# A change to a kernel

A Trainium2 kernel in Tile for eight cores. Each change is traced through the code before it is run; then its result is given, and at the end why.

## The inputs

From the reference program:

~~~python
D_MODEL = 1024
BATCH = 1
SEQ = 2048
DEPTH = 1
MLA_HEADS = 4
MLA_NOPE = 128
MLA_ROPE = 64
MLA_V = 128
Q_LORA = D_MODEL // 4
KV_LORA = D_MODEL // 8
MLA_QK = MLA_NOPE + MLA_ROPE
MLA_WIDTH = MLA_HEADS * MLA_V
DIFF_HEADS = 4
DIFF_D = 64
DIFF_V = 2 * DIFF_D
DIFF_QK_WIDTH = DIFF_HEADS * 2 * DIFF_D
DIFF_WIDTH = DIFF_HEADS * DIFF_V
MIX_WIDTH = MLA_WIDTH + DIFF_WIDTH
IN_WIDTH = Q_LORA + KV_LORA + MLA_ROPE + 2 * DIFF_QK_WIDTH + DIFF_WIDTH
SPLITS = (Q_LORA, Q_LORA + KV_LORA, Q_LORA + KV_LORA + MLA_ROPE,
          Q_LORA + KV_LORA + MLA_ROPE + DIFF_QK_WIDTH,
          Q_LORA + KV_LORA + MLA_ROPE + 2 * DIFF_QK_WIDTH)
D_FF = 4 * D_MODEL
N_BUCKETS = 32
MAX_DISTANCE = 128
ROPE_THETA = 10000.0
EPS = 1e-6
Q_BLOCK = 128
kernel_name = "hybrid_mla_diffattn_encoder_layer"
_drawn_inputs = setup_float32
def setup_float32(seed: int = 0) -> dict:
    key = jax.random.key(0)
    ks = jax.random.split(key, 24)
    f32 = jnp.float32
    def w(k, shape, fan_in):
        return jax.random.normal(k, shape, f32) * fan_in ** -0.5
    def gain(k, shape):
        return 1.0 + 0.02 * jax.random.normal(k, shape, f32)
    L = DEPTH
    return {
        "x": jax.random.normal(ks[0], (BATCH, SEQ, D_MODEL), f32),
        "attn_norm_w": gain(ks[1], (L, D_MODEL)),
        "w_in": w(ks[2], (L, D_MODEL, IN_WIDTH), D_MODEL),
        "q_a_norm_w": gain(ks[3], (L, Q_LORA)),
        "w_uq": w(ks[4], (L, Q_LORA, MLA_HEADS * MLA_QK), Q_LORA),
        "kv_a_norm_w": gain(ks[5], (L, KV_LORA)),
        "w_ukv": w(ks[6], (L, KV_LORA, MLA_HEADS * (MLA_NOPE + MLA_V)), KV_LORA),
        "mla_q_norm_w": gain(ks[7], (L, MLA_QK)),
        "mla_k_norm_w": gain(ks[8], (L, MLA_QK)),
        "diff_q_norm_w": gain(ks[9], (L, DIFF_D)),
        "diff_k_norm_w": gain(ks[10], (L, DIFF_D)),
        "lambda_q1": 0.1 * jax.random.normal(ks[11], (L, DIFF_D), f32),
        "lambda_k1": 0.1 * jax.random.normal(ks[12], (L, DIFF_D), f32),
        "lambda_q2": 0.1 * jax.random.normal(ks[13], (L, DIFF_D), f32),
        "lambda_k2": 0.1 * jax.random.normal(ks[14], (L, DIFF_D), f32),
        "diff_out_norm_w": gain(ks[15], (L, DIFF_V)),
        "w_out": w(ks[16], (L, MIX_WIDTH, D_MODEL), MIX_WIDTH),
        "mlp_norm_w": gain(ks[17], (L, D_MODEL)),
        "w_up": w(ks[18], (L, D_MODEL, D_FF), D_MODEL),
        "w_down": w(ks[19], (L, D_FF, D_MODEL), D_FF),
        "rel_bias": 0.5 * jax.random.normal(ks[20], (N_BUCKETS, DIFF_HEADS), f32),
    }
def setup_float32(seed=0):
    import zlib
    import numpy as np
    out = dict(_drawn_inputs(seed))
    spreads = {}
    factors = {'q_a_norm_w': 8.0,
     'kv_a_norm_w': 8.0,
     'mla_q_norm_w': 8.0,
     'mla_k_norm_w': 8.0,
     'diff_q_norm_w': 4.787,
     'diff_k_norm_w': 4.698,
     'lambda_k2': 2.838,
     'diff_out_norm_w': 27.606,
     'mlp_norm_w': 9.249}
    for name, (base, spread) in spreads.items():
        noise = np.random.default_rng([zlib.crc32(name.encode()), seed]).standard_normal(out[name].shape)
        drawn = base * np.exp(spread * noise) if base else spread * noise
        out[name] = __import__('jax').numpy.asarray(drawn.astype(out[name].dtype))
    for name, factor in factors.items():
        out[name] = (out[name] * factor).astype(out[name].dtype)
    return out
def setup_inputs():
    return {k: jnp.asarray(v).astype(jnp.bfloat16) for k, v in setup_float32(0).items()}
~~~

## The kernel

This version passes the check below. Parts that the changes do not touch are left out, as marked.

~~~python
import math
import ml_dtypes
import numpy as np
import concourse.bass as bass
from concourse import mybir
from concourse.libnrt import PhysicalAddress
from concourse.replica_groups import get_dma_mask_from_physical, logical_to_physical_core_id
BF = mybir.dt.bfloat16
HF = mybir.dt.float16
F32 = mybir.dt.float32
AF = mybir.ActivationFunctionType
ALU = mybir.AluOpType
AX = mybir.AxisListType
EPS = 1e-6
ALL = [list(range(8))]
LAM_INIT = 0.2
WA = 640
WB = 896
NA = 8
NWARM = 8
ET = mybir.EngineType
DK, DV, DQ = 0, 256, 512
KN, KR, VV, QN, QR = 0, 256, 384, 640, 768
def input_shard_spec():
    return {"rel_bias": (None, ("core_a", "core_b"))}
def _bucket(rel):
    ret = np.where(rel > 0, 16, 0)
    n = np.abs(rel)
    large = 8 + (
        np.log(np.maximum(n, 1).astype(np.float32) / np.float32(8))
        / np.float32(math.log(16.0))
        * np.float32(8)
    ).astype(np.int32)
    large = np.minimum(large, 15)
    return ret + np.where(n < 8, n, large)
# ... lines 36 to 40 left out
    sel = np.zeros((8, 128, 2), np.float32)
# ... lines 42 to 65 left out
    oh = np.zeros((32, 512), np.float32)
    oh[_bucket(rel), np.arange(512)] = 1.0
# ... lines 68 to 76 left out
def kernel(tc, ins, outs):
# ... lines 78 to 88 left out
    out = outs[0][0]
    def bc(ap, shape, axis):
        return ap.unsqueeze(axis).to_broadcast(shape)
    rcm = tc.sbuf_pool(name="rcv", bufs=1, side="right")
    rcv = rcm.__enter__()
    with tc.sbuf_pool(name="pers", bufs=1) as pers, tc.tile_pool(
        name="dr", bufs=1, space=bass.MemoryType.DRAM
    ) as dr:
        ident = pers.tile([128, 128], BF, name="ident")
        identh = pers.tile([128, 128], HF, name="identh")
        eps = pers.tile([128, 1], F32, name="eps")
        nln64 = pers.tile([128, 1], F32, name="nln64")
        gT = pers.tile([128, 32], F32, name="gT")
        wq = pers.tile([128, 4], F32, name="wq")
        near = rcv.tile([128, 384], HF, name="near")
        corner = pers.tile([128, 2, 128], HF, name="corner")
        nlam = pers.tile([128, 1], F32, name="nlam")
        recvA = rcv.tile([128, 8, WA], HF, name="recvA")
        recvB = rcv.tile([128, 8, WB], HF, name="recvB")
        KD = [rcv.tile([128, 2, 2, 8, 64], HF, name=f"KD{m}") for m in range(2)]
        QD = [rcv.tile([128, 2, 8, 64], HF, name=f"QD{m}") for m in range(2)]
        QM = rcv.tile([128, 2, 8, 64], HF, name="QM")
        QRZ = [rcv.tile([128, 2, 8, 64], HF, name=f"QRZ{o}") for o in range(2)]
        mixT = [pers.tile([128, 2, 8, 64], HF, name=f"mixT{b}") for b in range(2)]
        xres = [pers.tile([128, 1024], BF, name=f"xres{b}") for b in range(2)]
        send2 = [rcv.tile([128, 8, 2, 64], HF, name=f"send2_{b}") for b in range(2)]
        recv2 = [pers.tile([128, 8, 2, 64], HF, name=f"recv2_{b}") for b in range(2)]
        p1m = tc.sbuf_pool(name="ph1", bufs=1)
        p1 = p1m.__enter__()
        pwm = tc.sbuf_pool(name="ph1w", bufs=2)
        pw = pwm.__enter__()
        with tc.psum_pool(name="ps1", bufs=1) as ps1:
            xt = [p1.tile([128, 1024], BF, name=f"xt{t}") for t in range(2)]
            win = p1.tile([128, 8, 1984], BF, name="win")
            w_in = ins["w_in"][0].rearrange("(k p) f -> p k f", p=128)
            rowsA = p1.tile([8, 128], BF, name="rowsA")
            rows = p1.tile([32, 128], BF, name="rows")
# ... lines 126 to 138 left out
            wukv = p1.tile([128, 1024], BF, name="wukv")
            nc.sync.dma_start(out=wukv[:], in_=ins["w_ukv"][0])
            wuq = p1.tile([128, 2, 768], BF, name="wuq")
            nc.sync.dma_start(out=wuq[:], in_=ins["w_uq"][0].rearrange("(k p) f -> p k f", p=128))
            cs = p1.tile([128, 2, 2, 32], F32, name="cs")
            kmask = p1.tile([128, 1024], BF, name="kmask")
            sel = p1.tile([128, 2], F32, name="sel")
            oh = p1.tile([32, 512], BF, name="oh")
            tab = p1.tile([32, 1], BF, name="tab")
            lr = p1.tile([128, 2], BF, name="lr")
            lv = p1.tile([128, 4, 64], BF, name="lv")
# ... lines 150 to 187 left out
            sendA = p1.tile([128, 8, WA], HF, name="sendA")
            sendB = p1.tile([128, 8, WB], HF, name="sendB")
            sA = sendA[:].rearrange("p (g h) f -> p g h f", h=2)
            sB = sendB[:].rearrange("p (g h) f -> p g h f", h=2)
            def gtile(name="gp"):
                return ps1.tile([128, 512], F32, name=name, tag="g", bufs=5)
            def ttile(name="tp"):
                return ps1.tile([128, 1024], HF, name=name, tag="t", bufs=3)
            def gains(lo, hi):
                tp = ps1.tile([128, 1024], BF, name="gtp", tag="t", bufs=3)
                if lo == 0:
                    nc.tensor.transpose(tp[:, 0:8], rowsA[:], ident[0:8, 0:8])
                else:
                    nc.tensor.transpose(tp[:, 0:32], rows[:], ident[0:32, 0:32])
                nc.vector.tensor_copy(out=gT[:, lo:hi], in_=tp[:, lo:hi])
# ... lines 203 to 205 left out
            warm = ps1.tile([128, 512], F32, name="warm", tag="g", bufs=5)
# ... lines 207 to 209 left out
            junk = p1.tile([128, 1024], BF, name="junk")
            xT = p1.tile([128, 8, 256], HF, name="xT")
            rts = [p1.tile([128, 2], F32, name=f"r{t}") for t in range(2)]
            xns = [p1.tile([128, 1024], HF, name=f"xn{t}") for t in range(2)]
# ... lines 214 to 231 left out
            def proj(t, lo, w):
                ps = gtile()
                for k in range(8):
                    nc.tensor.matmul(
                        ps[:, :w], xT[:, k, t * 128:(t + 1) * 128], win[:, k, lo:lo + w], start=(k == 0), stop=(k == 7)
                    )
                return ps
            def dnorm_gen(t, lo):
                ps = proj(t, lo, 512)
                yield
                sq = pw.tile([128, 512], F32, name="sq")
                nc.scalar.activation(out=sq[:], in_=ps[:], func=AF.Square)
                yield
                ss = pw.tile([128, 8], F32, name="ss")
# ... lines 246 to 250 left out
                nrm = pw.tile([128, 512], HF, name="nrm")
# ... lines 252 to 270 left out
            def dv_gen(t):
                ps = proj(t, 1472, 512)
                yield
                dst = sA[:, :, 0, DV + t * 128:DV + t * 128 + 128]
                nc.scalar.activation(out=dst, in_=ps[:].rearrange("p (g f) -> p g f", g=4), func=AF.Copy)
                yield
                nc.vector.tensor_copy(out=sA[:, :, 1, DV + (1 - t) * 128:DV + (1 - t) * 128 + 128], in_=dst)
            def late_gains():
                gains(8, 32)
                nc.vector.tensor_tensor(out=wq[:, 0:1], in0=gT[:, 19:20], in1=gT[:, 20:21], op=ALU.mult)
                nc.vector.tensor_tensor(out=wq[:, 1:2], in0=gT[:, 21:22], in1=gT[:, 22:23], op=ALU.mult)
                nc.vector.tensor_tensor(out=wq[:, 2:3], in0=gT[:, 23:24], in1=gT[:, 24:25], op=ALU.mult)
                nc.vector.tensor_scalar(out=wq[:, 3:4], in0=gT[:, 25:26], scalar1=1.0 - LAM_INIT, scalar2=None, op0=ALU.mult)
                yield
            ckT = p1.tile([128, 2, 384], HF, name="ckT")
            kr32 = [p1.tile([128, 64], F32, name=f"kr32_{t}") for t in range(2)]
            krr = [p1.tile([128, 64], F32, name=f"krr_{t}") for t in range(2)]
            sk = [p1.tile([128, 3], F32, name=f"sk_{t}") for t in range(2)]
            def rope(dst, src, t, n):
                c = cs[:, t, 0, :].unsqueeze(1).unsqueeze(1).to_broadcast([128, n, 2, 32])
                s_ = cs[:, t, 1, :].unsqueeze(1).unsqueeze(1).to_broadcast([128, n, 2, 32])
                a = pw.tile([128, 4, 2, 32], F32, name="ropea")
                b = pw.tile([128, 4, 2, 32], F32, name="ropeb")
                nc.gpsimd.tensor_tensor(out=a[:, :n], in0=src, in1=c, op=ALU.mult)
                nc.gpsimd.tensor_tensor(out=b[:, :n], in0=src, in1=s_, op=ALU.mult)
                nc.gpsimd.tensor_tensor(out=dst[:, :, 0, :], in0=a[:, :n, 0, :], in1=b[:, :n, 1, :], op=ALU.subtract)
                nc.gpsimd.tensor_tensor(out=dst[:, :, 1, :], in0=a[:, :n, 1, :], in1=b[:, :n, 0, :], op=ALU.add)
            def run(gens, width=3, lag=2):
                todo, act, n = list(gens), [], 0
                while todo or act:
                    if todo and len(act) < width and n % lag == 0:
                        act.append(todo.pop(0))
                    for ge in list(act):
                        if next(ge, "end") == "end":
                            act.remove(ge)
                    n += 1
            def c_gen(t):
                ps = proj(t, 0, 448)
                yield
                st = sk[t]
                nc.scalar.activation(out=junk[:, 0:256], in_=ps[:, 0:256], func=AF.Square, scale=1.0 / 16, accum_out=st[:, 0:1])
                nc.scalar.activation(out=junk[:, 256:384], in_=ps[:, 256:384], func=AF.Square, scale=128.0 ** -0.5, accum_out=st[:, 1:2])
                nc.vector.tensor_copy(out=kr32[t][:], in_=ps[:, 384:448])
                yield
                f = pw.tile([128, 2], F32, name="fck")
                nc.scalar.activation(out=f[:], in_=st[:, 0:2], func=AF.Ln, bias=eps[:])
                nc.scalar.activation(out=f[:], in_=f[:], func=AF.Exp, scale=-0.5)
                nc.scalar.activation(out=junk[:, 384:448], in_=kr32[t][:], func=AF.Square, accum_out=st[:, 2:3])
                rope(krr[t][:].rearrange("p (n a b) -> p n a b", n=1, a=2), kr32[t][:].rearrange("p (n a b) -> p n a b", n=1, a=2), t, 1)
                yield
                ckn = pw.tile([128, 384], HF, name="ckn")
                nc.vector.tensor_scalar(out=ckn[:, 256:384], in0=ps[:, 256:384], scalar1=f[:, 1:2], scalar2=None, op0=ALU.mult)
                nc.vector.tensor_scalar(out=ckn[:, 0:256], in0=ps[:, 0:256], scalar1=f[:, 0:1], scalar2=None, op0=ALU.mult)
                yield
                tp = ttile()
                for cc_ in range(3):
                    nc.tensor.transpose(tp[:, cc_ * 128:(cc_ + 1) * 128], ckn[:, cc_ * 128:(cc_ + 1) * 128], identh[:])
                yield
                nc.vector.tensor_tensor(
                    out=ckT[:, t, :].rearrange("p (c i) -> p c i", c=3),
# ... lines 331 to 333 left out
                )
            run([dnorm_gen(0, 960), dnorm_gen(1, 960), dnorm_gen(0, 448), dnorm_gen(1, 448), c_gen(0), late_gains(), c_gen(1), dv_gen(0), dv_gen(1)], width=9, lag=1)
            with tc.collective(replica_groups=ALL, shared_outs=[recvA[:]], sems=1, stream="xa") as cc:
                (s,) = cc.sems
                cc.remote_dma_broadcast_einops(recvA[:], sendA[:], remote_sem=s, rearrange="R p S f -> S p R f")
                cc.wait_inc(s, 16, acquire=[recvA[:]])
            lrf = p1.tile([128, 4], F32, name="lrf")
            nc.vector.tensor_copy(out=lrf[:, 0:2], in_=lr[:])
            nc.vector.tensor_tensor(out=lrf[:, 2:3], in0=lrf[:, 0:1], in1=lrf[:, 1:2], op=ALU.subtract)
            nc.vector.scalar_tensor_tensor(out=lrf[:, 3:4], in0=lrf[:, 2:3], scalar=sel[:, 0:1], in1=lrf[:, 1:2], op0=ALU.mult, op1=ALU.add)
            for m, pr in ((0, slice(64, 72)), (1, slice(0, 64))):
                nc.vector.tensor_scalar(out=KD[m][pr, 0].rearrange("p a b c -> p (a b c)"), in0=kmask[pr, :], scalar1=lrf[pr, 2:3], scalar2=8.0, op0=ALU.mult, op1=ALU.mult)
            tb = p1.tile([32, 128], BF, name="tb")
            nc.vector.tensor_copy(out=tb[:], in_=tab[:].to_broadcast([32, 128]))
            ps = gtile()
            nc.tensor.matmul(ps[:], tb[:], oh[:], start=True, stop=True)
            vrep = p1.tile([128, 512], HF, name="vrep")
            nc.vector.tensor_scalar(out=vrep[:], in0=ps[:], scalar1=lrf[:, 3:4], scalar2=8.0, op0=ALU.subtract, op1=ALU.mult)
            scr = dr.tile([128 * 512], HF, name="scr")
            nc.sync.dma_start(out=scr[:].rearrange("(p f) -> p f", p=128), in_=vrep[:])
            nc.sync.dma_start(
                out=near[:], in_=scr[127:127 + 128 * 511].rearrange("(p f) -> p f", f=511)[:, 0:384]
            )
            lp = p1.tile([128, 2, 64], F32, name="lp")
            nc.vector.tensor_tensor(out=lp[:], in0=lv[:, 0:4:2, :], in1=lv[:, 1:4:2, :], op=ALU.mult)
            l2 = p1.tile([128, 2], F32, name="l2")
            nc.vector.tensor_reduce(out=l2[:], in_=lp[:], axis=AX.X, op=ALU.add)
            nc.scalar.activation(out=l2[:], in_=l2[:], func=AF.Exp)
            nc.vector.tensor_scalar(out=nlam[:], in0=l2[:, 1:2], scalar1=l2[:, 0:1], scalar2=-LAM_INIT, op0=ALU.subtract, op1=ALU.add)
        acm = tc.sbuf_pool(name="att", bufs=2, side="right")
        ap_ = acm.__enter__()
        with tc.psum_pool(name="psA", bufs=1) as psa:
            wp = mp = mb = None
            wmp, mmp = tc.sbuf_pool(name="wts", bufs=1), tc.sbuf_pool(name="mlp", bufs=1)
            def load_weights():
                nonlocal wp, mp
# ... lines 370 to 373 left out
                wo = wp.tile([128, 8, 1024], BF, name="wo")
                wup = wp.tile([128, 8, 4096], BF, name="wup")
                wdnA = wp.tile([128, NA, 1024], BF, name="wdnA")
                nc.sync.dma_start(out=wo[:], in_=ins["w_out"][0].rearrange("(k p) f -> p k f", p=128))
                wu_v = ins["w_up"][0].rearrange("(k p) f -> p k f", p=128)
                for c in range(8):
                    nc.sync.dma_start(out=wup[:, :, c * 512:(c + 1) * 512], in_=wu_v[:, :, c * 512:(c + 1) * 512])
                for c in range(NA // 4):
                    nc.sync.dma_start(out=wdnA[:, c * 4:(c + 1) * 4, :], in_=wd_v[:, c * 4:(c + 1) * 4, :])
                return wo, wup, wdnA
            wd_v = ins["w_down"][0].rearrange("(k p) f -> p k f", p=128)
            def stile(name="S"):
                return psa.tile([128, 2, 512], F32, name=name, tag="S", bufs=3)
            def ttile2(dt):
                return psa.tile([128, 1024], dt, name="tp2", tag="t", bufs=1)
            def emit_S(u, o):
                kind, t, m = u["kind"], u["t"], u["m"]
                j, blk = t % 4, t // 4
                s = stile()
                u["S"].append(s)
                rs = slice(2 * j, 2 * j + 2)
                if kind == 0:
                    for b in range(2):
                        nc.tensor.matmul(
                            s[:, b, :],
                            QM[:, blk, rs, :],
                            recvB[:, :, KN + o * 128 + b * 64:KN + o * 128 + b * 64 + 64],
                            start=True,
                            stop=False,
                        )
                    for b in range(2):
                        nc.tensor.matmul(
                            s[:, b, :], QRZ[o][:, blk, rs, :], recvB[:, :, KR + b * 64:KR + b * 64 + 64], start=False, stop=True
                        )
                else:
                    adds = [[], []]
                    if o == 0:
                        lo, hi = max(0, t * 128 - 128), min(1024, t * 128 + 256)
                        for b in range(2):
                            a0, a1 = max(lo, b * 512), min(hi, b * 512 + 512)
                            if a0 < a1:
                                off = a0 - (t * 128 - 128)
                                adds[b].append((a0 - b * 512, a1 - b * 512, near[:, off:off + a1 - a0]))
                    elif t == 0:
                        adds[1].append((384, 512, corner[:, 0, :]))
                    elif t == 7:
                        adds[0].append((0, 128, corner[:, 1, :]))
                    pr = slice(0, 72) if m == 0 else slice(0, 128)
                    for b in range(2):
                        nc.tensor.matmul(
                            s[:, b, :], QD[m][pr, blk, rs, :], KD[m][pr, o, b], start=True, stop=(not adds[b])
                        )
                    for b in range(2):
                        for n, (a0, a1, src) in enumerate(adds[b]):
                            nc.tensor.matmul(s[:, b, a0:a1], identh[:], src, start=False, stop=True)
                nc.vector.tensor_reduce(out=u["mx"][:, o:o + 1], in_=s[:], axis=AX.XY, op=ALU.max)
            def emit_nm(u):
                sc = u["sc"]
                nc.vector.tensor_scalar(
                    out=u["mx"][:, 2:3], in0=u["mx"][:, 0:1], scalar1=u["mx"][:, 1:2], scalar2=-sc, op0=ALU.max, op1=ALU.mult
                )
            def emit_exp(u, o):
                nc.scalar.activation(
                    out=u["P"][:, o].transpose([0, 2, 1, 3]),
                    in_=u["S"][o][:].rearrange("p b (r i) -> p b r i", r=8),
                    func=AF.Exp,
                    scale=u["sc"],
                    bias=u["mx"][:, 2:3],
                    accum_out=u["st"][:, u["m"], o:o + 1],
                )
            def recvA_copies():
                for o in range(2):
                    for m in range(2):
                        pr = slice(64 * m, 64 * m + 64)
                        src = recvA[pr, :, DK + o * 128:DK + o * 128 + 128].rearrange("p r (b i) -> p b r i", b=2)
                        qsrc = recvA[pr, :, DQ:DQ + 128].rearrange("p r (b i) -> p b r i", b=2)
                        if o == 0:
                            nc.vector.tensor_copy(out=KD[m][pr, o], in_=src)
                            nc.scalar.activation(out=QD[m][pr], in_=qsrc, func=AF.Copy)
                        else:
                            nc.vector.tensor_copy(out=KD[m][pr, o], in_=src)
            def tbank(t):
                if t == 0:
                    return ttile2(HF)
                return psa.tile([128, 512], F32, name="tO", tag="O", bufs=1)[:].bitcast(HF)
            def kv_gen(t):
                knn = pw.tile([128, 512], HF, name="knn")
                krn = pw.tile([128, 4, 2, 64], HF, name="krn")
                ssk = pw.tile([128, 4], F32, name="ssk")
                ps = stile("kvp")
                for hp in range(2):
                    nc.tensor.matmul(ps[:, hp, :], ckT[:, t, 256:384], wukv[:, hp * 512:(hp + 1) * 512], start=True, stop=True)
                v4 = ps[:].rearrange("p h (a b) -> p (h a) b", a=2)
                yield
                sq = pw.tile([128, 4, 128], F32, name="sq")
                nc.scalar.activation(out=sq[:], in_=v4[:, :, 0:128], func=AF.Square)
                yield
                nc.vector.tensor_reduce(out=ssk[:], in_=sq[:], axis=AX.X, op=ALU.add)
                nc.vector.tensor_scalar(out=ssk[:], in0=ssk[:], scalar1=sk[t][:, 2:3], scalar2=1.0 / 192, op0=ALU.add, op1=ALU.mult)
                nc.scalar.activation(out=sB[:, :, 0, VV + t * 128:VV + t * 128 + 128], in_=v4[:, :, 128:256], func=AF.Copy)
                yield
                nc.scalar.activation(out=ssk[:], in_=ssk[:], func=AF.Ln, bias=eps[:])
                nc.scalar.activation(out=ssk[:], in_=ssk[:], func=AF.Exp, scale=-0.5)
                yield
                nc.vector.tensor_tensor(
                    out=knn[:].rearrange("p (a b) -> p a b", a=4), in0=v4[:, :, 0:128], in1=bc(ssk[:], [128, 4, 128], 2), op=ALU.mult
                )
                for d in range(2):
                    nc.gpsimd.tensor_tensor(
                        out=krn[:, :, d, :],
                        in0=krr[t][:].unsqueeze(1).to_broadcast([128, 4, 64]),
                        in1=bc(ssk[:], [128, 4, 64], 2),
                        op=ALU.mult,
                    )
                yield
                tp = tbank(0)
                for c in range(4):
                    nc.tensor.transpose(tp[:, c * 128:(c + 1) * 128], knn[:, c * 128:(c + 1) * 128], identh[:])
                yield
                for c in range(4):
                    nc.tensor.transpose(tp[:, 512 + c * 128:512 + (c + 1) * 128], krn[:, c].rearrange("p d f -> p (d f)"), identh[:])
                dst = sB[:, :, 0, KN + t * 128:KN + t * 128 + 128]
                nc.vector.tensor_copy(out=dst, in_=tp[:, 0:512].rearrange("p (g f) -> p g f", g=4))
                yield
                for h in range(2):
                    o = t if h == 0 else 1 - t
                    pr = slice(64 * o, 64 * o + 64)
                    nc.scalar.activation(out=sB[pr, :, h, KR:KR + 128], in_=tp[pr, 512:1024].rearrange("p (g f) -> p g f", g=4), func=AF.Copy)
                nc.vector.tensor_copy(out=sB[:, :, 1, KN + (1 - t) * 128:KN + (1 - t) * 128 + 128], in_=dst)
                nc.vector.tensor_copy(out=sB[:, :, 1, VV + (1 - t) * 128:VV + (1 - t) * 128 + 128], in_=sB[:, :, 0, VV + t * 128:VV + t * 128 + 128])
            def q_gen(t):
                qnn = pw.tile([128, 512], HF, name="qnn")
                q32 = pw.tile([128, 4, 2, 32], F32, name="q32")
                qrr = pw.tile([128, 4, 2, 2, 32], HF, name="qrr")
                ps = stile("qp")
                for hp in range(2):
                    for k in range(2):
                        nc.tensor.matmul(ps[:, hp, 0:384], ckT[:, t, k * 128:(k + 1) * 128], wuq[:, k, hp * 384:(hp + 1) * 384], start=(k == 0), stop=(k == 1))
                yield
                sq = pw.tile([128, 2, 384], F32, name="sqq", bufs=1)
                nc.scalar.activation(out=sq[:], in_=ps[:, :, 0:384], func=AF.Square)
                yield
                ssq = pw.tile([128, 4], F32, name="ssq")
                nc.vector.tensor_reduce(out=ssq[:], in_=sq[:].rearrange("p h (a b) -> p (h a) b", a=2), axis=AX.X, op=ALU.add)
                yield
                nc.scalar.activation(out=ssq[:], in_=ssq[:], func=AF.Ln, scale=1.0 / 192, bias=eps[:])
                nc.scalar.activation(out=ssq[:], in_=ssq[:], func=AF.Exp, scale=-0.5)
                yield
                for hp in range(2):
                    v3 = ps[:, hp, 0:384].rearrange("p (a b) -> p a b", a=2)
                    nc.vector.tensor_tensor(
                        out=q32[:, 2 * hp:2 * hp + 2].rearrange("p a b c -> p a (b c)"),
                        in0=v3[:, :, 128:192],
                        in1=bc(ssq[:, 2 * hp:2 * hp + 2], [128, 2, 64], 2),
                        op=ALU.mult,
                    )
                yield
                for hp in range(2):
                    v3 = ps[:, hp, 0:384].rearrange("p (a b) -> p a b", a=2)
                    nc.vector.tensor_tensor(
                        out=qnn[:, hp * 256:(hp + 1) * 256].rearrange("p (a b) -> p a b", a=2),
                        in0=v3[:, :, 0:128],
                        in1=bc(ssq[:, 2 * hp:2 * hp + 2], [128, 2, 128], 2),
                        op=ALU.mult,
                    )
                rope(qrr[:, :, 0], q32[:], t, 4)
                nc.gpsimd.tensor_copy(out=qrr[:, :, 1], in_=qrr[:, :, 0])
                yield
                tp = tbank(1)
                for c in range(4):
                    nc.tensor.transpose(tp[:, c * 128:(c + 1) * 128], qnn[:, c * 128:(c + 1) * 128], identh[:])
                yield
                nc.vector.tensor_scalar(out=sB[:, :, t, QN:QN + 128], in0=tp[:, 0:512].rearrange("p (g f) -> p g f", g=4), scalar1=wq[:, 0:1], scalar2=None, op0=ALU.mult)
                yield
                for c in range(4):
                    nc.tensor.transpose(tp[:, 512 + c * 128:512 + (c + 1) * 128], qrr[:, c].rearrange("p d a b -> p (d a b)"), identh[:])
                yield
                nc.scalar.activation(out=sB[:, :, t, QR:QR + 128], in_=tp[:, 512:1024].rearrange("p (g f) -> p g f", g=4), func=AF.Copy, scale=wq[:, 1:2])
            def xb():
                with tc.collective(replica_groups=ALL, shared_outs=[recvB[:]], sems=1, stream="xb") as cc:
                    (sm,) = cc.sems
                    cc.remote_dma_broadcast_einops(recvB[:], sendB[:], remote_sem=sm, rearrange="R p S f -> S p R f")
                    cc.wait_inc(sm, 16, acquire=[recvB[:]])
            def xb2():
                nc.gpsimd.tensor_copy(out=QM[:], in_=recvB[:, :, QN:QN + 128].rearrange("p r (b i) -> p b r i", b=2))
                for o in range(2):
                    pr = slice(64 * o, 64 * o + 64)
                    nc.gpsimd.tensor_copy(out=QRZ[o][pr], in_=recvB[pr, :, QR:QR + 128].rearrange("p r (b i) -> p b r i", b=2))
            pvq = []
            step = {"k": 0}
            def emit_post(u):
                st, kind = u["st"], u["kind"]
                if kind == 1 and u["m"] == 0:
                    return
                n = 2 if kind == 1 else 1
                nc.vector.tensor_tensor(out=st[:, 0:n, 2], in0=st[:, 0:n, 0], in1=st[:, 0:n, 1], op=ALU.add)
                nc.vector.reciprocal(st[:, 0:n, 3], st[:, 0:n, 2])
                P = u["P"]
                rl2 = None
                if kind == 1:
                    cf = ap_.tile([128, 2], F32, name="cf", bufs=4)
                    nc.vector.tensor_scalar(
                        out=cf[:, 0:1], in0=st[:, 0, 2:3], scalar1=st[:, 1, 3:4], scalar2=nlam[:], op0=ALU.mult, op1=ALU.mult
                    )
                    nc.vector.tensor_scalar(out=P[:], in0=P[:], scalar1=cf[:, 0:1], scalar2=None, op0=ALU.mult)
                    rl2 = cf[:, 1:2]
                    nc.vector.tensor_scalar(
                        out=rl2, in0=st[:, 0, 3:4], scalar1=st[:, 0, 3:4], scalar2=1.0 / 128, op0=ALU.mult, op1=ALU.mult
                    )
                    for o in range(2):
                        nc.gpsimd.tensor_tensor(out=P[:, o], in0=P[:, o], in1=u["P0"][:, o], op=ALU.add)
                d = {"P": P, "t": u["t"], "kind": kind, "rl": st[:, 0, 3:4], "rl2": rl2}
                pvq.append((d, 0, step["k"] + (2 if kind else 1)))
                pvq.append((d, 1, step["k"] + (2 if kind else 1)))
            state = {"av": None, "tail": None, "n": 0}
            def emit_av(d, o, PT):
                kind = d["kind"]
                rv, off = (recvB, VV) if kind == 0 else (recvA, DV)
                if o == 0:
                    d["O"] = psa.tile([128, 512], F32, name="O", tag="O", bufs=1)
                O = d["O"][:, 0:128]
                for rr in range(8):
                    nc.tensor.matmul(
                        O, PT[:, rr, :], rv[:, rr, off + o * 128:off + o * 128 + 128], start=(o == 0 and rr == 0), stop=(o == 1 and rr == 7)
                    )
                if o == 0:
                    return
                ob = ap_.tile([128, 128], HF, name="ob")
                if kind == 0:
                    nc.vector.tensor_scalar(out=ob[:], in0=O, scalar1=d["rl"], scalar2=None, op0=ALU.mult)
                else:
                    sq = ap_.tile([128, 128], F32, name="osq", bufs=1)
                    ss = ap_.tile([128, 2], F32, name="oss")
                    nc.scalar.activation(out=sq[:], in_=O, func=AF.Square, accum_out=ss[:, 0:1])
                    nc.scalar.activation(out=ss[:, 0:1], in_=ss[:, 0:1], func=AF.Ln, scale=d["rl2"], bias=eps[:])
                    nc.scalar.activation(out=ss[:, 1:2], in_=ss[:, 0:1], func=AF.Exp, scale=-0.5)
                    nc.vector.tensor_scalar(out=ob[:], in0=O, scalar1=d["rl"], scalar2=ss[:, 1:2], op0=ALU.mult, op1=ALU.mult)
                state["tail"] = (d, ob)
            def emit_tail():
                if state["tail"] is None:
                    return
                d, ob = state["tail"]
                state["tail"] = None
                t, kind = d["t"], d["kind"]
                j, blk = t % 4, t // 4
                tp = d["O"][:, 128:192].bitcast(HF)
                nc.tensor.transpose(tp, ob[:], identh[:])
                dst = send2[blk][:, 2 * j:2 * j + 2, kind, :]
                src = tp.rearrange("p (r i) -> p r i", r=2)
                if kind == 0:
                    nc.vector.tensor_copy(out=dst, in_=src)
                else:
                    nc.vector.tensor_scalar(out=dst, in0=src, scalar1=wq[:, 3:4], scalar2=None, op0=ALU.mult)
            def filler(eng):
                prev = state["av"]
                state["av"] = None
                emit_tail()
                if pvq and pvq[0][2] <= step["k"]:
                    d, o, _ = pvq.pop(0)
                    tp = ttile2(BF)
                    for rr in range(8):
                        nc.tensor.transpose(tp[:, rr * 128:(rr + 1) * 128], d["P"][:, o, rr].rearrange("p b i -> p (b i)"), ident[:])
                    PT = ap_.tile([128, 8, 128], BF, name="PT", bufs=3)
                    flat = PT[:].rearrange("p a b -> p (a b)")
                    if eng == "v":
                        nc.vector.tensor_copy(out=flat, in_=tp[:])
                    else:
                        nc.scalar.activation(out=flat, in_=tp[:], func=AF.Copy)
                    state["av"] = (d, o, PT)
                if prev is not None:
                    emit_av(*prev)
            def exchange(blk):
                with tc.collective(replica_groups=ALL, shared_outs=[recv2[blk][:]], sems=1, stream=f"x{blk}") as cc:
                    (sm,) = cc.sems
                    cc.remote_dma_broadcast_einops(recv2[blk][:], send2[blk][:], remote_sem=sm, rearrange="R p S k f -> S p R k f")
                    cc.wait_inc(sm, 16, acquire=[recv2[blk][:]])
                nc.gpsimd.tensor_copy(out=mixT[blk][:], in_=recv2[blk][:].transpose([0, 2, 1, 3]))
            x2s, h2Ts, uTs = {}, {}, {}
            def outproj(blk):
                x2 = (mp if blk == 0 else mb).tile([128, 1024], F32, name=f"x2_{blk}")
                x2s[blk] = x2
                ps = stile("op")
                for n in range(2):
                    for c in range(8):
                        kind, gg = c // 4, c % 4
                        nc.tensor.matmul(ps[:, n, :], mixT[blk][:, kind, 2 * gg:2 * gg + 2, :], wo[:, c, n * 512:(n + 1) * 512], start=(c == 0), stop=(c == 7))
                nc.vector.tensor_tensor(out=x2[:], in0=ps[:].rearrange("p a b -> p (a b)"), in1=xres[blk][:], op=ALU.add)
                ss = mp.tile([128, 2], F32, name="mss", bufs=2)
                jk = mp.tile([128, 1024], BF, name="mjk")
                nc.scalar.activation(out=jk[:], in_=x2[:], func=AF.Square, scale=1.0 / 32, accum_out=ss[:, 0:1])
                nc.scalar.activation(out=ss[:, 0:1], in_=ss[:, 0:1], func=AF.Ln, bias=eps[:])
                nc.scalar.activation(out=ss[:, 1:2], in_=ss[:, 0:1], func=AF.Exp, scale=-0.5)
                h2 = mp.tile([128, 1024], HF, name="h2")
                nc.vector.tensor_scalar(out=h2[:], in0=x2[:], scalar1=ss[:, 1:2], scalar2=None, op0=ALU.mult)
                return h2
            def h2tr(blk, h2):
                tp = ttile2(HF)
                for k in range(8):
                    nc.tensor.transpose(tp[:, k * 128:(k + 1) * 128], h2[:, k * 128:(k + 1) * 128], identh[:])
                h2T = (mp if blk == 0 else mb).tile([128, 8, 128], HF, name=f"h2T{blk}")
                nc.vector.tensor_tensor(out=h2T[:], in0=tp[:].rearrange("p (k c) -> p k c", k=8), in1=bc(gT[:, 8:16], [128, 8, 128], 2), op=ALU.mult)
                h2Ts[blk] = h2T
            DIFF = lambda t: ("d", t)
            MLA = lambda t: ("m", t)
            order = [DIFF(0), DIFF(1), DIFF(2), DIFF(3), MLA(0), DIFF(4), MLA(1), DIFF(5), MLA(2), DIFF(6), MLA(3), DIFF(7), MLA(4), MLA(5), MLA(6), MLA(7)]
            units = []
            for kd, t in order:
                if kd == "d":
                    st = None
                    for m in range(2):
                        units.append({"kind": 1, "t": t, "m": m, "sc": 0.125})
                else:
                    units.append({"kind": 0, "t": t, "m": 0, "sc": 192.0 ** -0.5})
            if True:
                run([kv_gen(0), q_gen(0), kv_gen(1), q_gen(1)], width=4, lag=1)
                nc.vector.tensor_scalar(out=corner[:, 0, :], in0=near[:, 0:128], scalar1=sel[:, 0:1], scalar2=None, op0=ALU.mult)
                nc.vector.tensor_scalar(out=corner[:, 1, :], in0=near[:, 256:384], scalar1=sel[:, 1:2], scalar2=None, op0=ALU.mult)
                recvA_copies()
                xb()
                wo, wup, wdnA = load_weights()
                prev = None
                cur = None
                h2p = None
                for k in range(len(units) + 3):
                    step["k"] = k
                    u = units[k] if k < len(units) else None
                    if u is not None:
                        kind, m = u["kind"], u["m"]
                        u["S"] = []
                        u["mx"] = ap_.tile([128, 4], F32, name="mx", bufs=4)
                        u["P"] = ap_.tile([128, 2, 8, 2, 64], BF, name=f"P{kind}{m}", bufs=3 if (m or kind == 0) else 2)
                        if m == 0:
                            cur = ap_.tile([128, 2, 4], F32, name="st", bufs=6)
# ... lines 707 to 709 left out
                        emit_S(u, 0)
                    if prev is not None:
                        emit_exp(prev, 0)
                    filler("v")
                    if u is not None:
                        emit_S(u, 1)
                    if prev is not None:
                        emit_exp(prev, 1)
                    filler("a")
                    if u is not None:
                        emit_nm(u)
                    if prev is not None:
                        emit_post(prev)
                    prev = u
                    if k == 6:
                        xb2()
                    if k == 21:
                        exchange(0)
                    if k == 24:
                        h2p = outproj(0)
                    if k == 25:
                        h2tr(0, h2p)
                step["k"] = 99
                while pvq or state["av"] or state["tail"]:
                    filler("a")
                exchange(1)
            msm.__exit__(None, None, None)
            acm.__exit__(None, None, None)
            rcm.__exit__(None, None, None)
            with tc.sbuf_pool(name="mlpB", bufs=1, side="right") as mb:
                NB = 32 - NA
                wdnB = mb.tile([128, NB, 1024], BF, name="wdnB")
                for c in range(NB // 4):
                    nc.sync.dma_start(out=wdnB[:, c * 4:(c + 1) * 4, :], in_=wd_v[:, NA + c * 4:NA + (c + 1) * 4, :])
                def up(blk):
                    uT = mb.tile([128, 32, 128], BF, name=f"uT{blk}")
                    uTs[blk] = uT
                    for fc in range(4):
                        ps = stile("up")
                        pv_ = ps[:].rearrange("p a (b c) -> p (a b) c", c=128)
                        for q in range(8):
                            for k in range(8):
                                nc.tensor.matmul(pv_[:, q, :], wup[:, k, (fc * 8 + q) * 128:(fc * 8 + q + 1) * 128], h2Ts[blk][:, k, :], start=(k == 0), stop=(k == 7))
                        ur = mb.tile([128, 1024], HF, name="ur", bufs=2)
                        nc.scalar.activation(out=ur[:], in_=ps[:].rearrange("p a b -> p (a b)"), func=AF.Relu)
                        nc.vector.tensor_tensor(out=uT[:, fc * 8:(fc + 1) * 8, :].rearrange("p a b -> p (a b)"), in0=ur[:], in1=ur[:], op=ALU.mult)
                ro = wup[:, :, 0:2048]
                pieces = [(0, 0, 512), (0, 512, 512), (1, 0, 512), (1, 512, 256), (1, 768, 256)]
                def down(blk, lo, w):
                    osb = ro[:, 0, blk * 1024 + lo:blk * 1024 + lo + w]
                    ps = stile("dn")
                    for c in range(32):
                        wd = wdnA[:, c] if c < NA else wdnB[:, c - NA]
                        nc.tensor.matmul(ps[:, 0, 0:w], uTs[blk][:, c, :], wd[:, lo:lo + w], start=(c == 0), stop=(c == 31))
                    nc.vector.tensor_tensor(out=osb, in0=ps[:, 0, 0:w], in1=x2s[blk][:, lo:lo + w], op=ALU.add)
                    return osb
                pem = tc.manual_schedule(engines={ET.PE})
                pem.__enter__()
                up(0)
                h2p = outproj(1)
                h2tr(1, h2p)
                up(1)
                with tc.collective(replica_groups=ALL, shared_outs=[ro[:, 1:8]], sems=len(pieces), stream="out") as cc:
                    osbs = [down(*p) for p in pieces]
                    pem.__exit__(None, None, None)
                    for arm in tc.SwitchCoreId([ET.Pool, ET.SP], n=256):
# ... lines 776 to 778 left out
                        if r == 0:
# ... lines 780 to 784 left out
                            for n, (blk, lo, w) in enumerate(pieces):
                                cc.wait_inc(cc.sems[n], total, acquire=[ro[:, 1:8, blk * 1024 + lo:blk * 1024 + lo + w]])
                                for h in range(2):
                                    ob_ = h * 1024 + blk * 512
                                    nc.sync.dma_start(
                                        out=out[ob_:ob_ + 512, lo:lo + w].rearrange("(r i) f -> i r f", r=8),
                                        in_=ro[64 * h:64 * h + 64, :, blk * 1024 + lo:blk * 1024 + lo + w],
# ... lines 792 to 807 left out
~~~

## The check

Each version is built for the chip and then run in the instruction-level simulator with its race detector on. The run must end, and the outputs must be finite and agree with the reference within bounds. A version can fail by a data race, a semaphore race, a deadlock, NaN or inf, wrong values, a read of memory that it has not written, or a refusal by the build. The simulator fills memory that was never written with NaN and refuses most reads of bytes that still belong to an earlier tile. Tile gives a tile its slot at its first write; tiles of one tag take their slots in the order in which the code first writes them, while other ready work may be reordered; a deadlock over slots is found when the kernel is built. The race detector takes semaphore waits and drains, with what follows from them, as order. Queue order serves between TensorE's matmuls and transposes, except in the row-tile case below; on another engine it does not order a compute instruction's write after an earlier compute instruction's read, whatever the distance. It also counts as data races, when nothing orders them, two engines on one PSUM bank and 32-partition quadrant, reads included; two matmuls from different row tiles of one tiling mode into one bank and quadrant; and two Pool instructions in which different Q7 cores both read or both write the same 16 partitions, the cores being counted from each operand's start partition. A wait on an engine's compute instruction covers its earlier compute instructions. Most reads of SBUF or PSUM bytes last written under another tensor's name are refused, padding included.

## Change 1, to the kernel above

~~~diff
--- before.py
+++ after.py
@@ -337,29 +337,6 @@
                 (s,) = cc.sems
                 cc.remote_dma_broadcast_einops(recvA[:], sendA[:], remote_sem=s, rearrange="R p S f -> S p R f")
                 cc.wait_inc(s, 16, acquire=[recvA[:]])
-            lrf = p1.tile([128, 4], F32, name="lrf")
-            nc.vector.tensor_copy(out=lrf[:, 0:2], in_=lr[:])
-            nc.vector.tensor_tensor(out=lrf[:, 2:3], in0=lrf[:, 0:1], in1=lrf[:, 1:2], op=ALU.subtract)
-            nc.vector.scalar_tensor_tensor(out=lrf[:, 3:4], in0=lrf[:, 2:3], scalar=sel[:, 0:1], in1=lrf[:, 1:2], op0=ALU.mult, op1=ALU.add)
-            for m, pr in ((0, slice(64, 72)), (1, slice(0, 64))):
-                nc.vector.tensor_scalar(out=KD[m][pr, 0].rearrange("p a b c -> p (a b c)"), in0=kmask[pr, :], scalar1=lrf[pr, 2:3], scalar2=8.0, op0=ALU.mult, op1=ALU.mult)
-            tb = p1.tile([32, 128], BF, name="tb")
-            nc.vector.tensor_copy(out=tb[:], in_=tab[:].to_broadcast([32, 128]))
-            ps = gtile()
-            nc.tensor.matmul(ps[:], tb[:], oh[:], start=True, stop=True)
-            vrep = p1.tile([128, 512], HF, name="vrep")
-            nc.vector.tensor_scalar(out=vrep[:], in0=ps[:], scalar1=lrf[:, 3:4], scalar2=8.0, op0=ALU.subtract, op1=ALU.mult)
-            scr = dr.tile([128 * 512], HF, name="scr")
-            nc.sync.dma_start(out=scr[:].rearrange("(p f) -> p f", p=128), in_=vrep[:])
-            nc.sync.dma_start(
-                out=near[:], in_=scr[127:127 + 128 * 511].rearrange("(p f) -> p f", f=511)[:, 0:384]
-            )
-            lp = p1.tile([128, 2, 64], F32, name="lp")
-            nc.vector.tensor_tensor(out=lp[:], in0=lv[:, 0:4:2, :], in1=lv[:, 1:4:2, :], op=ALU.mult)
-            l2 = p1.tile([128, 2], F32, name="l2")
-            nc.vector.tensor_reduce(out=l2[:], in_=lp[:], axis=AX.X, op=ALU.add)
-            nc.scalar.activation(out=l2[:], in_=l2[:], func=AF.Exp)
-            nc.vector.tensor_scalar(out=nlam[:], in0=l2[:, 1:2], scalar1=l2[:, 0:1], scalar2=-LAM_INIT, op0=ALU.subtract, op1=ALU.add)
         acm = tc.sbuf_pool(name="att", bufs=2, side="right")
         ap_ = acm.__enter__()
         with tc.psum_pool(name="psA", bufs=1) as psa:
@@ -559,6 +536,33 @@
                 for o in range(2):
                     pr = slice(64 * o, 64 * o + 64)
                     nc.gpsimd.tensor_copy(out=QRZ[o][pr], in_=recvB[pr, :, QR:QR + 128].rearrange("p r (b i) -> p b r i", b=2))
+            def bias_gen():
+                lrf = p1.tile([128, 4], F32, name="lrf")
+                nc.vector.tensor_copy(out=lrf[:, 0:2], in_=lr[:])
+                nc.vector.tensor_tensor(out=lrf[:, 2:3], in0=lrf[:, 0:1], in1=lrf[:, 1:2], op=ALU.subtract)
+                nc.vector.scalar_tensor_tensor(out=lrf[:, 3:4], in0=lrf[:, 2:3], scalar=sel[:, 0:1], in1=lrf[:, 1:2], op0=ALU.mult, op1=ALU.add)
+                for m, pr in ((0, slice(64, 72)), (1, slice(0, 64))):
+                    nc.vector.tensor_scalar(out=KD[m][pr, 0].rearrange("p a b c -> p (a b c)"), in0=kmask[pr, :], scalar1=lrf[pr, 2:3], scalar2=8.0, op0=ALU.mult, op1=ALU.mult)
+                tb = p1.tile([32, 128], BF, name="tb")
+                nc.vector.tensor_copy(out=tb[:], in_=tab[:].to_broadcast([32, 128]))
+                ps = stile("bp")[:, 0, :]
+                nc.tensor.matmul(ps, tb[:], oh[:], start=True, stop=True)
+                yield
+                vrep = p1.tile([128, 512], HF, name="vrep")
+                nc.vector.tensor_scalar(out=vrep[:], in0=ps, scalar1=lrf[:, 3:4], scalar2=8.0, op0=ALU.subtract, op1=ALU.mult)
+                scr = dr.tile([128 * 512], HF, name="scr")
+                nc.sync.dma_start(out=scr[:].rearrange("(p f) -> p f", p=128), in_=vrep[:])
+                nc.sync.dma_start(
+                    out=near[:], in_=scr[127:127 + 128 * 511].rearrange("(p f) -> p f", f=511)[:, 0:384]
+                )
+                lp = p1.tile([128, 2, 64], F32, name="lp")
+                nc.vector.tensor_tensor(out=lp[:], in0=lv[:, 0:4:2, :], in1=lv[:, 1:4:2, :], op=ALU.mult)
+                l2 = p1.tile([128, 2], F32, name="l2")
+                nc.vector.tensor_reduce(out=l2[:], in_=lp[:], axis=AX.X, op=ALU.add)
+                yield
+                nc.scalar.activation(out=l2[:], in_=l2[:], func=AF.Exp)
+                yield
+                nc.vector.tensor_scalar(out=nlam[:], in0=l2[:, 1:2], scalar1=l2[:, 0:1], scalar2=-LAM_INIT, op0=ALU.subtract, op1=ALU.add)
             pvq = []
             step = {"k": 0}
             def emit_post(u):
@@ -585,19 +589,28 @@
                 d = {"P": P, "t": u["t"], "kind": kind, "rl": st[:, 0, 3:4], "rl2": rl2}
                 pvq.append((d, 0, step["k"] + (2 if kind else 1)))
                 pvq.append((d, 1, step["k"] + (2 if kind else 1)))
-            state = {"av": None, "tail": None, "n": 0}
+            state = {"av": None, "tail": None, "ob": None}
             def emit_av(d, o, PT):
                 kind = d["kind"]
                 rv, off = (recvB, VV) if kind == 0 else (recvA, DV)
                 if o == 0:
-                    d["O"] = psa.tile([128, 512], F32, name="O", tag="O", bufs=1)
+                    if "OB" not in state:
+                        state["OB"] = psa.tile([128, 512], F32, name="O", tag="O", bufs=1)
+                    state["n"] = state.get("n", 0) ^ 1
+                    d["O"] = state["OB"][:, 256 * state["n"]:256 * state["n"] + 256]
                 O = d["O"][:, 0:128]
                 for rr in range(8):
                     nc.tensor.matmul(
                         O, PT[:, rr, :], rv[:, rr, off + o * 128:off + o * 128 + 128], start=(o == 0 and rr == 0), stop=(o == 1 and rr == 7)
                     )
-                if o == 0:
+                if o == 1:
+                    state["ob"] = d
+            def emit_ob():
+                d = state["ob"]
+                if d is None:
                     return
+                state["ob"] = None
+                kind, O = d["kind"], d["O"][:, 0:128]
                 ob = ap_.tile([128, 128], HF, name="ob")
                 if kind == 0:
                     nc.vector.tensor_scalar(out=ob[:], in0=O, scalar1=d["rl"], scalar2=None, op0=ALU.mult)
@@ -616,7 +629,7 @@
                 state["tail"] = None
                 t, kind = d["t"], d["kind"]
                 j, blk = t % 4, t // 4
-                tp = d["O"][:, 128:192].bitcast(HF)
+                tp = ttile2(HF)[:, 0:128]
                 nc.tensor.transpose(tp, ob[:], identh[:])
                 dst = send2[blk][:, 2 * j:2 * j + 2, kind, :]
                 src = tp.rearrange("p (r i) -> p r i", r=2)
@@ -628,6 +641,9 @@
                 prev = state["av"]
                 state["av"] = None
                 emit_tail()
+                emit_ob()
+                if prev is not None:
+                    emit_av(*prev)
                 if pvq and pvq[0][2] <= step["k"]:
                     d, o, _ = pvq.pop(0)
                     tp = ttile2(BF)
@@ -640,8 +656,6 @@
                     else:
                         nc.scalar.activation(out=flat, in_=tp[:], func=AF.Copy)
                     state["av"] = (d, o, PT)
-                if prev is not None:
-                    emit_av(*prev)
             def exchange(blk):
                 with tc.collective(replica_groups=ALL, shared_outs=[recv2[blk][:]], sems=1, stream=f"x{blk}") as cc:
                     (sm,) = cc.sems
@@ -685,7 +699,7 @@
                 else:
                     units.append({"kind": 0, "t": t, "m": 0, "sc": 192.0 ** -0.5})
             if True:
-                run([kv_gen(0), q_gen(0), kv_gen(1), q_gen(1)], width=4, lag=1)
+                run([kv_gen(0), q_gen(0), bias_gen(), kv_gen(1), q_gen(1)], width=5, lag=1)
                 nc.vector.tensor_scalar(out=corner[:, 0, :], in0=near[:, 0:128], scalar1=sel[:, 0:1], scalar2=None, op0=ALU.mult)
                 nc.vector.tensor_scalar(out=corner[:, 1, :], in0=near[:, 256:384], scalar1=sel[:, 1:2], scalar2=None, op0=ALU.mult)
                 recvA_copies()
@@ -713,11 +727,11 @@
                     filler("v")
                     if u is not None:
                         emit_S(u, 1)
+                    if u is not None:
+                        emit_nm(u)
                     if prev is not None:
                         emit_exp(prev, 1)
                     filler("a")
-                    if u is not None:
-                        emit_nm(u)
                     if prev is not None:
                         emit_post(prev)
                     prev = u
@@ -730,7 +744,7 @@
                     if k == 25:
                         h2tr(0, h2p)
                 step["k"] = 99
-                while pvq or state["av"] or state["tail"]:
+                while pvq or state["av"] or state["tail"] or state["ob"]:
                     filler("a")
                 exchange(1)
             msm.__exit__(None, None, None)
~~~

### Trace

1. The diff, hunk by hunk.
 - The `lrf`/`KD` mask/`tb`/`vrep`/`scr`/`near`/`lp`/`l2`/`nlam` block leaves the `ps1` section.
 - It returns as `bias_gen()`, with `ps = stile("bp")[:, 0, :]` (tag "S", 3 slots of 2 banks) in place of `gtile()`.
 - `state` changes its keys: "ob" is added, and "n" is dropped and read by `get`.
 - `emit_av`: one "O" tile is kept in `state["OB"]`, with halves of 256 columns alternating. Evacuation is split into `emit_ob`.
 - `emit_tail`: its `tp` is now `ttile2(HF)[:, 0:128]` (tag "t", 1 slot).
 - `filler`: order is now tail, ob, av of `prev`, then the eight transposes.
 - `run` gets five generators, width 5.
 - `emit_nm(u)` moves ahead of `emit_exp(prev, 1)`.
 - The drain loop also tests `state["ob"]`.

2. Moved bias block. Are its inputs still alive? `lr`, `lv`, `tab`, `oh`, `sel` and `kmask` are `p1` tiles, and `p1` stays open, since `kv_gen` reads `ckT` and `wukv` there. `load_weights()` runs after `run(...)`. `near` and `nlam` are read first by the `corner` lines and by `emit_post`, both after `run` has exhausted `bias_gen`. `KD[m][pr, 0]` for the mask covers partitions 64..71 and 0..63; `recvA_copies` writes 0..63 and 64..127 of the other map, so they do not overlap. The matmul operands are BF [32,128] and [32,512], with an output of 512 fp32 in one bank. All are legal.

3. Does the fifth "S" tile make a slot cycle? First writes in pass one are kv0, q0, bp, kv1, q1, over 3 slots. kv1 and q1 each wait for one of these slots to come free. kv0's last reader, the `knn` multiply, needs kv0's Square, reduce, Ln and Exp, none of which depends on kv1; q0's `qnn` is likewise independent of q1. On PE, kv0's transposes may stand behind kv1's matmul, but kv0's release needs no transpose. In code order kv1's reduce precedes kv0's `knn` on VectorE, yet bp itself is released by `vrep`, which needs only `lrf` and the matmul, and kv1 can take that slot. No cycle follows.

4. The halves of `OB`. A `start=True` matmul clears bits over the whole bank and its quadrants, as the Trainium skill's PSUM page states; does that break an open group? Groups come out of `pvq` as (d,0), (d,1), (next,0), so d's group has ended (`stop` at o == 1) before the next one starts. Only bits are cleared, and data in the other half remains. `emit_ob` reads one half on VectorE or ScalarE while the next `emit_av` writes the other half of the same bank. Both are accesses to the single tile `OB`, whose same-bank pairs on two engines Tile serialises. The earlier `tO` tiles in tag "O" finish before `OB` is first written.

5. `emit_tail` in the "t" slot. `tp` is HF, as are `ob` and `identh`, and 128 columns have unit step. It is written and copied out before the same filler's `ttile2(BF)` in code order, so slot order follows dataflow. `state["ob"]` set in one filler is consumed in the next before `emit_av` can set it again; `emit_tail` precedes `emit_ob`, so `state["tail"]` is not overwritten either. The drain loop's extra test covers the last ob.

6. `emit_nm` moved: `u["mx"][:, 0:2]` is filled by both `emit_S` calls beforehand, and `emit_exp(prev, 1)` reads another unit's `mx` (4 slots). It closes.

7. The pipeline is now one filler longer: previously av(o=1) and the ob shared a filler, with the tail in the next. Now av is in filler f, ob in f+1 and tail in f+2. Does each `exchange` still come after its last tail? `exchange(1)` follows the full drain, so block 1 is complete. `exchange(0)` sits at a fixed `k == 21`, so it must be counted.

8. Units by k: D0 at 0,1; D1 2,3; D2 4,5; D3 6,7; M0 8; D4 9,10; M1 11; D5 12,13; M2 14; D6 15,16; M3 17; D7 18,19; M4..M7 20..23. A unit is posted at the end of step k+1, and is ready two steps later (diff) or one (MLA). Each step has two fillers, each popping at most one entry, from the head only.
 - D0: posted 2, ready 4, popped 4v and 4a.
 - D3: posted 8, ready 10, popped 10. M0: ready 10, popped 11.
 - D4: posted 11, popped 13. M1: ready 13, popped 14.
 - D5: posted 14, popped 16. M2: popped 17.
 - D6: unit 16, posted 17, ready 19, popped 19v and 19a.
 - M3: unit 17, posted 18, ready 19, behind D6, so popped 20v (o=0) and 20a (o=1).

9. M3 has t = 3, so blk = 0, j = 3. Before the change: o=1 popped at 20a, `emit_av` with its ob at 21v, `emit_tail` at 21a, then `exchange(0)` at the end of step 21. That just fits. After it: popped 20a; `emit_av` (o=1) at 21v sets `state["ob"]`; `emit_ob` at 21a sets `state["tail"]`; `emit_tail` runs at 22v. `exchange(0)` is still emitted at the end of step 21, ahead of it.

10. What does `exchange(0)` read, then? `cc.remote_dma_broadcast_einops(recv2[blk][:], send2[blk][:], ...)` reads all of `send2[0]`. The range `send2[0][:, 6:8, 0, :]` is written only by `dst = send2[blk][:, 2 * j:2 * j + 2, kind, :]` with t = 3, kind = 0. Its only printed write now comes one filler later. Tile takes dependencies in traced order, so the later tail becomes a write after the read and cannot be brought forward. The other block-0 parts are in time: M2's tail is at 19v, D3's at 12v.

11. Could an earlier write cover these bytes? `send2` is a tile of `rcv`, and no printed line fills it. Lines 150 to 187 are left out and might hold memsets; nothing printed supports one for `send2`. If they did, the block-0 mix for t = 3 would be stale, giving wrong values. Without one, the bytes hold the simulator's NaN when the broadcast reads them.

12. Weighing. The bias move, slot rotation, shared bank and reordered max all close. The fixed `k == 21` does not: on every schedule and every core the exchange reads M3's part of `send2[0]` before its first write. The expected failure is a read of never-written memory, and wrong values would need an unseen fill.

Verdict before the run: it reads memory that it has not written, or goes out of bounds (chance of passing: 4 in 100).

### Result

The version read memory that it had not written, or went out of bounds.

~~~text
concourse.bass_interp.WorkerFailure: Worker process crashed during simulation: 2 (exit code 1), 3 (exit code 1), 5 (exit code 1), 7 (exit code 1), 8 (exit code 1)
Worker 2 raised RuntimeError: Attempt to read data for sbuf tensor send2_0_127 (id: 27) accessed memory that's partially uninitialized
(The other workers' errors are in this exception's `raised`, and on stderr.)
~~~

## Trying a fix

Steps 9 and 10 found it. Tensor `send2_0_127` (id 27), "partially uninitialized" on worker 2, is `send2[0]`: M3's columns 6:8, kind 0, are written by the tail at 22v, after the exchange at `k == 21`. The repair moves that exchange to the end of step 22.

~~~diff
--- before.py
+++ after.py
@@ -738,5 +738,5 @@
                     if k == 6:
                         xb2()
-                    if k == 21:
+                    if k == 22:
                         exchange(0)
                     if k == 24:
~~~

M3's tail is emitted at 22v and `exchange(0)` at the end of step 22, so all of `send2[0]` is written first. `outproj(0)` at 24 still follows `mixT[0]`, and the loop runs to 26. No space is added. The remaining risk is a fault that the stop hid, in the alternating halves of `OB`, the longer drain or the MLP; steps 4 to 7 argue against one in the first two. Chance of passing: 90 in 100.

The patched version passed the check.

The pass confirms the order: the last block-0 tail is at 22v, the exchange at the end of step 22. The patch cures the fault and keeps the whole change, but leaves one step less between that exchange and `outproj(0)`. `k == 22` is still a hand count; a further stage would need it recounted, with 24 and 25. The moved bias block was not tested alone, and nothing was run on a chip.

## Why change 1 failed

A read traced before the bytes' only write cannot see it, as the code and the message show. With `rearrange=` the broadcast is a push from each core's own `send2[0]`, and `cc.wait_inc` guards `recv2[0]`, not that read. Before the change only the filler count protected it. A chip would be harmed too (not run): leftover bytes would go out as block 0's MLA part to the receivers of slices 6 and 7.

The trace in hindsight. The forecast was right, by the real cause. Steps 7 to 10 decided it, and their counts hold, "M2's tail is at 19v, D3's at 12v" included. At least two statements of step 3 are false, though its conclusion holds. `run` admits one generator per pass, so the five first writes fall in passes one to five, in the order given, not all in "pass one". kv0's `knn` is therefore in pass five and kv1's reduce in pass six, so the reduce does not precede `knn` in code order. Step 2's "of the other map" is loose: within each `KD[m]` the mask and the copies take different partitions of the same map. Step 11 left a doubt, lines 150 to 187, which might have filled `send2`; the message settles it, since the bytes were uninitialized. The patched version keeps the moved bias block, the shared `OB` halves and the reordered `emit_nm`, so the conclusions of steps 2 to 6 stand under this check.

To carry over. When a change adds a stage to a software pipeline, recount the step at which the last producer for each fixed-step consumer (here `if k == 21:`) is emitted, queue delays included.
